# A change to a kernel

A Trainium2 kernel in Tile for eight cores. Each change is traced through the code before it is run; then its result is given, and at the end why.

## The inputs

From the reference program:

~~~python
D_MODEL = 2048
BATCH = 1
SEQ = 256
DEPTH = 1
D_MIX = D_MODEL
D_ATTN = D_MIX // 2
D_SSM = D_MIX - D_ATTN
HEAD_DIM = 128
N_HEADS = D_ATTN // HEAD_DIM
N_KV = 2
HEADS_PER_KV = N_HEADS // N_KV
D_KV = N_KV * HEAD_DIM
CMP_LEN = 32
CMP_STRIDE = 16
CMP_HIDDEN = HEAD_DIM
SEL_BLOCK = 64
N_SELECT = 16
WINDOW = 512
WIN_Q_BLOCK = 128
SEL_Q_BLOCK = 32
N_BUCKETS = 32
MAX_DISTANCE = 128
SSM_GROUP = 16
SSM_GROUPS = D_SSM // SSM_GROUP
SSM_STATE = 64
D_FF = 5632
EPS = 1e-6
N_IN = D_ATTN + 6 * D_KV + 3 * N_HEADS + D_SSM
NEG = -1e30
kernel_name = "hymba_nsa_s5_macaron_block"
~~~

The reference program's inputs, by name, type and shape, before any split over the cores:

~~~text
x: bfloat16 [1, 256, 2048]
ffn1_norm: bfloat16 [1, 2048]
ffn1_w1: bfloat16 [1, 2048, 5632]
ffn1_w3: bfloat16 [1, 2048, 5632]
ffn1_w2: bfloat16 [1, 5632, 2048]
mix_norm: bfloat16 [1, 2048]
w_in: bfloat16 [1, 2048, 3608]
cmp_pe_k: bfloat16 [1, 32, 128]
cmp_w1_k: bfloat16 [1, 4096, 128]
cmp_b1_k: bfloat16 [1, 128]
cmp_w2_k: bfloat16 [1, 128, 128]
cmp_pe_v: bfloat16 [1, 32, 128]
cmp_w1_v: bfloat16 [1, 4096, 128]
cmp_b1_v: bfloat16 [1, 128]
cmp_w2_v: bfloat16 [1, 128, 128]
rel_bias: bfloat16 [32, 8]
ssm_lam_re: bfloat16 [1, 64, 64]
ssm_lam_im: bfloat16 [1, 64, 64]
ssm_log_step: bfloat16 [1, 64]
ssm_b_re: bfloat16 [1, 64, 64, 16]
ssm_b_im: bfloat16 [1, 64, 64, 16]
ssm_c_re: bfloat16 [1, 64, 16, 64]
ssm_c_im: bfloat16 [1, 64, 16, 64]
ssm_d: bfloat16 [1, 1024]
glu_w: bfloat16 [1, 1024, 1024]
glu_b: bfloat16 [1, 1024]
w_out: bfloat16 [1, 2048, 2048]
ffn2_norm: bfloat16 [1, 2048]
ffn2_w1: bfloat16 [1, 2048, 5632]
ffn2_w3: bfloat16 [1, 2048, 5632]
ffn2_w2: bfloat16 [1, 5632, 2048]
final_norm: bfloat16 [2048]
~~~

## The kernel

This version passes the check below. Parts that the changes do not touch are left out, as marked.

~~~python
import math
import ml_dtypes
import numpy as np
import concourse.bass as bass
from concourse import mybir
BF = mybir.dt.bfloat16
HF = mybir.dt.float16
F32 = mybir.dt.float32
ACT = mybir.ActivationFunctionType
ALU = mybir.AluOpType
AX = mybir.AxisListType
MESH = ("core_a", "core_b", "hbm")
NH = 2
T = 256 // NH
EPS = 1e-6
PS = 2.0 ** -6
NEG = -1e30
MAGIC = 12582912.0
GC = math.sqrt(2.0 / math.pi)
L = 8
C = 32
Cn = C // NH
def input_shard_spec():
    col3 = (None, None, MESH)
    return {
        "ffn1_w1": col3, "ffn1_w3": col3, "ffn1_w2": (None, MESH, None),
        "ffn2_w1": col3, "ffn2_w3": col3, "ffn2_w2": (None, MESH, None),
        "mix_norm": (None, MESH), "ffn2_norm": (None, MESH), "final_norm": (MESH,),
        "rel_bias": (None, MESH),
        "ssm_lam_re": (None, MESH, None), "ssm_lam_im": (None, MESH, None),
# ... lines 31 to 35 left out
def _buckets():
    d = np.arange(256)
    nf = np.maximum(d, 1).astype(np.float32)
    large = 16 + (np.log(nf / np.float32(16)) / np.float32(math.log(8.0)) * np.float32(16)).astype(np.int32)
    large = np.minimum(large, 31)
    return np.where(d < 16, d, large)
def _consts():
    idn = np.eye(128, dtype=np.float32)
# ... lines 44 to 54 left out
    b = ml_dtypes.bfloat16
    return idn.astype(b), cst.astype(b), oh.astype(b)
def kernel(tc, ins, outs):
    nc = tc.nc
    V, S, G, PE, Q = nc.vector, nc.scalar, nc.gpsimd, nc.tensor, nc.sync
# ... lines 60 to 63 left out
    oh_d = nc.inline_tensor(oh_np, "oh_tab")
    pid = Q.partition_id()
    pG = pid // 4
    pj = pid % 4
    vG = V.partition_id() // 4
    P = tc.tile_pool
    with P(name="w", bufs=1) as wp, P(name="a", bufs=1) as ap, P(name="tmp", bufs=1) as tp, \
            P(name="psA", bufs=4, space=bass.MemoryType.PSUM) as psA, \
            P(name="psB", bufs=4, space=bass.MemoryType.PSUM) as psB, \
            P(name="dr", bufs=1, space=bass.MemoryType.DRAM) as dp:
        def pa(shape, dt=F32, tag="A"):
            pool = psA if tag == "A" else psB
            return pool.tile(shape, dt, tag=tag, name="ps" + tag)
        hr = range(NH)
        rs = [ap.tile([128, 8, 256], HF, name=f"rs{h}") for h in hr]
        hg = [ap.tile([128, 8, 256], HF, name=f"hg{h}") for h in hr]
        ss1 = [ap.tile([128, 8, 1], F32, name=f"ss1_{h}") for h in hr]
        ss2 = [ap.tile([128, 8, 1], F32, name=f"ss2_{h}") for h in hr]
        ss3 = [ap.tile([128, 8, 1], F32, name=f"ss3_{h}") for h in hr]
        nbs = [(0, 7), (7, 8)]
        kvall = [ap.tile([128, 8, T], HF, name=f"kvall{h}") for h in hr]
        cpall = [ap.tile([128, 8, 2 * nbs[h][1]], F32, name=f"cpall{h}") for h in hr]
        yall = [ap.tile([128, 8, T], BF, name=f"yall{h}") for h in hr]
        aall = [ap.tile([128, 8, T], HF, name=f"aall{h}") for h in hr]
        sall = [ap.tile([128, 8, T], BF, name=f"sall{h}") for h in hr]
        shared = []
        for grp in (rs, hg, ss1, ss2, ss3, kvall, cpall, yall, aall, sall):
            shared += [t[:] for t in grp]
        with tc.collective(replica_groups=[list(range(8))], shared_outs=shared, sems=13 * NH) as cc, \
                tc.manual_schedule():
            semi = [0]
            def send(dst, src, **kw):
                s = cc.sems[semi[0]]
                semi[0] += 1
                inc = cc.remote_dma_broadcast_einops(dst, src, remote_sem=s, **kw)
                cc.wait_inc(s, inc, acquire=[dst])
            def bcast(dst, src):
                f = " ".join("abc"[:len(src.shape) - 1])
                send(dst, src, repeat=f"R p {f} -> S p R {f}")
            def a2a(dst, src):
                send(dst, src, rearrange="R p S f -> S p R f")
            dmas = []
            def ld(o, i, depth=0):
                d = Q.dma_start(out=o, in_=i)
                if depth:
                    tc.add_manual_dep(d.ins, dmas[-depth].ins.name,
                                      mybir.DependencyInfo(mybir.DependencyClass.Sync, mybir.DependencyReason.DATA),
                                      reason="load queue depth")
                dmas.append(d)
            idb = ap.tile([128, 128], BF, name="idb")
            idf = ap.tile([128, 128], F32, name="idf")
            idh = ap.tile([128, 128], HF, name="idh")
            onesf = ap.tile([128, 128], F32, name="onesf")
            onesb = ap.tile([128, 1], BF, name="onesb")
            mhalf = ap.tile([128, 2], F32, name="mhalf")
            cst = ap.tile([128, 297], BF, name="cst")
            jb = cst[:, 0:128]
            xoT = ap.tile([128, 2, 256], F32, name="xoT")
            h1 = ap.tile([128, 2, 256], F32, name="h1")
            R1 = ap.tile([128, 256], F32, name="R1")
            hid1 = ap.tile([128, 6, 256], HF, name="hid1")
            wu = wp.tile([128, 16, 128], BF, name="wu")
            wkv = wp.tile([128, 16, 128], BF, name="wkv")
            wc = wp.tile([128, 16, 67], BF, name="wc")
            wq = wp.tile([128, 16, 128], BF, name="wq")
            ep_ctx = P(name="early", bufs=1)
            ep = ep_ctx.__enter__()
            xr = ep.tile([128, 2, 2048], BF, name="xr")
            g1r = ep.tile([16, 128], BF, name="g1r")
            b1b = ap.tile([128, 2], BF, name="b1b")
            cw2 = ap.tile([128, 2, 128], BF, name="cw2")
            gm = ap.tile([128, 2, 2], BF, name="gm")
            gfb = ap.tile([128, 256], BF, name="gfb")
            lam = ep.tile([128, 2, 4], BF, name="lam")
            lsb = ep.tile([128, 4], BF, name="lsb")
            bcz = ep.tile([128, 2, 4, 2, 16], BF, name="bcz")
            cl = ep.tile([128, 2, 2, 64], BF, name="cl")
            dcol = ap.tile([128, 2], BF, name="dcol")
            rb = ap.tile([33, 1], BF, name="rb")
            ohb = ep.tile([33, 512], BF, name="ohb")
            xo = ep.tile([128, 2, 256], BF, name="xo")
# ... lines 145 to 148 left out
            G.memset(rb[:], NEG)
            xv = ins["x"][0].rearrange("(a p) c -> p a c", p=128)
            def w13_tiles(sfx):
                return (wp.tile([128, 16, 768], BF, name="w13a" + sfx, tag="w13a"),
                        wp.tile([128, 16, 640], BF, name="w13b" + sfx, tag="w13b"))
            def w13_loads(w, n1, n3):
                v1 = ins[n1][0].rearrange("(j p) c -> p j c", p=128)
                v3 = ins[n3][0].rearrange("(j p) c -> p j c", p=128)
                res = [[], []]
                for kc in range(4):
                    ks = slice(kc * 4, kc * 4 + 4)
                    res[0].append([(w[0][:, ks, 0:384], v1[:, ks, 0:384]), (w[0][:, ks, 384:768], v3[:, ks, 0:384])])
                    res[1].append([(w[1][:, ks, 0:320], v1[:, ks, 384:704]), (w[1][:, ks, 384:640], v3[:, ks, 384:640])])
                res[1][0].insert(0, (w[1][:, :, 320:384], v3[:, :, 640:704]))
                return res
            def wsl(w, k, i, b):
                if i < 3:
                    return w[0][:, k, b * 384 + i * 128:b * 384 + i * 128 + 128]
                if i < 5:
                    return w[1][:, k, b * 384 + (i - 3) * 128:b * 384 + (i - 3) * 128 + 128]
                return w[1][:, k, 256:384]
            def w2_tiles(sfx):
                return [wp.tile([128, 2048], BF, name=f"w2_{i}{sfx}", tag=f"w2_{i}") for i in range(6)]
            def w2_load(w2, nm, depth):
                for i in range(6):
                    n = 128 if i < 5 else 64
                    ld(w2[i][0:n, :], ins[nm][0, i * 128:i * 128 + n, :], depth)
            w13 = w13_tiles("x")
            l1 = w13_loads(w13, "ffn1_w1", "ffn1_w3")
            w2 = w2_tiles("x")
            def small(o, i):
                G.dma_start(out=o, in_=i)
            for a, nm in enumerate(("re", "im")):
                small(lam[:, a, :], ins["ssm_lam_" + nm][0].rearrange("(m two) p -> (two p) m", two=2))
            for two in range(2):
                sl = slice(64 * two, 64 * two + 64)
                small(lsb[sl, :], ins["ssm_log_step"][0].rearrange("(m two) -> two m", two=2)[two, :].partition_broadcast(64))
            for two in range(2):
                sl = slice(64 * two, 64 * two + 64)
                for a, nm in enumerate(("re", "im")):
                    small(bcz[sl, a, :, two, :], ins["ssm_b_" + nm][0].rearrange("(m two) p h -> two p m h", two=2)[two])
            small(rb[0:32, :], ins["rel_bias"][:, :])
            small(ohb[:], oh_d[:, :])
            small(dcol[:, 0:1], ins["ssm_d"].rearrange("o f -> f o"))
            small(dcol[:, 1:2], ins["glu_b"].rearrange("o f -> f o"))
            for a, nm in enumerate(("mix_norm", "ffn2_norm")):
                small(gm[:, a, :], ins[nm][0].rearrange("(m p) -> p m", p=128))
            for a, nm in enumerate(("k", "v")):
                small(b1b[:, a:a + 1], ins["cmp_b1_" + nm].rearrange("o f -> f o"))
            ld(idb[:], id_d[:, :])
            ld(g1r[:], ins["ffn1_norm"][0].rearrange("(j p) -> j p", p=128))
            ld(xr[:, :, 0:512], xv[:, :, 0:512])
            ld(xr[:, :, 512:1024], xv[:, :, 512:1024])
            ld(cst[:], cst_d[:, :])
            for kc in range(4):
                for o, i in l1[0][kc]:
                    ld(o, i, 4)
                if kc < 2:
                    ld(xr[:, :, (kc + 2) * 512:(kc + 3) * 512], xv[:, :, (kc + 2) * 512:(kc + 3) * 512], 3)
                if kc == 1:
                    for a, nm in enumerate(("re", "im")):
                        clv = ins["ssm_c_" + nm][0].rearrange("g h p -> (g h) p")
                        ld(cl[:, a, :, :], clv.unsqueeze(1).broadcast_to([128, 2, 64]), 3)
            for kc in range(4):
                for o, i in l1[1][kc]:
                    ld(o, i, 4)
            ld(xo[:], xv[:, :, bass.ds(pid * 256, 256)], 3)
            for a, nm in enumerate(("k", "v")):
                ld(cw2[:, a, :], ins["cmp_w2_" + nm][0], 3)
            ld(gfb[:], ins["final_norm"][:].partition_broadcast(128), 3)
            w2_load(w2, "ffn1_w2", 3)
            win = ins["w_in"][0].rearrange("(j p) c -> p j c", p=128)
            for q_ in range(2):
                ks = slice(8 * q_, 8 * q_ + 8)
                ld(wu[:, ks, :], win[:, ks, bass.ds(2584 + pid * 128, 128)], 3)
            for q_ in range(2):
                ks = slice(8 * q_, 8 * q_ + 8)
                ld(wkv[:, ks, :], win[:, ks, bass.ds(1536 + pj * 256 + pG * 128, 128)], 3)
            ld(wc[:, :, 0:32], win[:, :, bass.ds(1024 + pG * 128 + pj * 32, 32)], 3)
            ld(wc[:, :, 32:64], win[:, :, bass.ds(1280 + pG * 128 + pj * 32, 32)], 3)
            ld(wc[:, :, 64:67], win[:, :, bass.ds(2560 + pid * 3, 3)], 3)
            for q_ in range(2):
                ks = slice(8 * q_, 8 * q_ + 8)
                ld(wq[:, ks, :], win[:, ks, bass.ds(pid * 128, 128)], 3)
            def rstd_from(ssq, n):
                ms = tp.tile([128, n], F32, name="ms", tag="ms", bufs=2)
                V.tensor_scalar(ms[:], ssq, PS * PS / 2048.0, PS * PS * EPS, ALU.mult, ALU.add)
                r = tp.tile([128, n], F32, name="rs", tag="rs", bufs=2)
                G.tensor_tensor(r[:], ms[:], mhalf[:, 0:n], op=ALU.pow)
                return r
            def bcast_rows(r, n, R, c0):
                ps = pa([128, n * 128], F32)
                for i in range(n):
                    dg = tp.tile([128, 128], F32, name="dg", tag="dg", bufs=2)
                    V.tensor_scalar(dg[:], idf[:], r[:, i:i + 1], None, ALU.mult)
                    PE.matmul(ps[:, i * 128:(i + 1) * 128], onesf[:], dg[:], start=True, stop=True)
                S.copy(R[:, c0:c0 + n * 128], ps[:])
            def hid_evict(psg, psu, Rg, Ru, dst, n, w):
                g_ = tp.tile([128, 256], F32, name="g_", tag="g_", bufs=2)
                V.tensor_tensor(g_[0:n, 0:w], psg, Rg, op=ALU.mult)
                th = tp.tile([128, 256], F32, name="th", tag="th", bufs=2)
                S.activation(th[0:n, 0:w], g_[0:n, 0:w], ACT.Tanh, scale=0.5)
                u_ = tp.tile([128, 256], F32, name="u_", tag="u_", bufs=2)
                V.scalar_tensor_tensor(u_[0:n, 0:w], psu, PS, Ru, ALU.mult, ALU.mult)
                V.scalar_tensor_tensor(g_[0:n, 0:w], th[0:n, 0:w], 1.0, g_[0:n, 0:w], ALU.add, ALU.mult)
                V.tensor_tensor(dst, g_[0:n, 0:w], u_[0:n, 0:w], op=ALU.mult)
# ... lines 255 to 258 left out
            g1 = ap.tile([128, 16], F32, name="g1")
            V.tensor_scalar(g1[:], g1ps[:], PS, None, ALU.mult)
            xT = ep.tile([128, 16, 256], HF, name="xT")
            def xtrans(c):
                for kq in (2 * c, 2 * c + 1):
                    ps = pa([128, 2, 256], BF)
                    for k in range(2):
                        for tt in range(2):
                            PE.transpose(ps[:, k, tt * 128:tt * 128 + 128], xr[:, tt, (kq * 2 + k) * 128:(kq * 2 + k + 1) * 128], idb[:])
                    if kq % 2 == 0 or c >= 2:
                        V.tensor_tensor(xT[:, kq * 2:kq * 2 + 2, :], ps[:],
                                        g1[:, kq * 2:kq * 2 + 2].unsqueeze(2).broadcast_to([128, 2, 256]), op=ALU.mult)
                    else:
                        for k in range(2):
                            S.activation(xT[:, kq * 2 + k, :], ps[:, k, :], ACT.Copy, scale=g1[:, kq * 2 + k:kq * 2 + k + 1])
            sq0 = tp.tile([128, 2], F32, name="sq0")
            R0 = R1
            def xstats():
                for tt in range(2):
                    junk = ep.tile([128, 2048], BF, name="junk", tag="jk")
                    S.activation(junk[:], xr[:, tt, :], ACT.Square, accum_out=sq0[:, tt:tt + 1])
                return rstd_from(sq0[:], 2)
            def up1(accs, tiles, ks, korder=True):
                def mm(k, a_, i):
                    for b in range(2 if i < 5 else 1):
                        PE.matmul(a_[:, b * 256:(b + 1) * 256], wsl(w13, k, i, b), xT[:, k, :],
                                  start=(k == 0 and b == 0), stop=(k == 15 and (b == 1 or i == 5)))
                if korder:
                    for k in ks:
                        for a_, i in zip(accs, tiles):
                            mm(k, a_, i)
                else:
                    for a_, i in zip(accs, tiles):
                        for k in ks:
                            mm(k, a_, i)
            def hid1_evict(a_, i):
                if i < 5:
                    hid_evict(a_[:, 0:256], a_[:, 256:512], R0[:], R0[:], hid1[:, i, :], 128, 256)
                else:
                    hid_evict(a_[0:64, 0:256], a_[64:128, 0:256], R0[0:64, :], R0[64:128, :], hid1[0:64, 5, :], 64, 256)
            dcf = ap.tile([128, 2], F32, name="dcf")
            H = ap.tile([128, 384], BF, name="H")
            cmask = ap.tile([128, 15], F32, name="cmask")
            A = ap.tile([128, 2, 9, 4], F32, name="Apow")
            Gn = ap.tile([128, 2, 9, 128], BF, name="Gn")
            ET = ap.tile([128, 2, 8, 128], BF, name="ET")
            Kd = ap.tile([128, 8, 128], BF, name="Kd")
            cosR = ap.tile([128, NH, 4, Cn], F32, name="cosR")
            sO = ap.tile([128, 2, NH, 4, Cn], F32, name="sO")
            rho = ap.tile([128, 2, 4, Cn], F32, name="rho")
            gmf = ap.tile([128, 2, 2], F32, name="gmf")
            def prep():
                def t4(name, n=4):
                    return ep.tile([128, n], F32, name=name)
                lamf = ep.tile([128, 2, 4], F32, name="lamf")
# ... lines 314 to 320 left out
                magn = ep.tile([128, 9, 4], F32, name="magn")
                V.tensor_tensor(magn[:], zz[:].unsqueeze(1).broadcast_to([128, 9, 4]), cst[:, 256:265].unsqueeze(2).broadcast_to([128, 9, 4]), op=ALU.mult)
                S.activation(magn[:], magn[:], ACT.Exp)
                tz, e1, e2 = t4("tz"), t4("e1"), t4("e2")
                S.activation(tz[:], zz[:], ACT.Tanh, scale=0.5)
                mult = cst[:, 256:297].unsqueeze(2).broadcast_to([128, 41, 4])
                vv = ep.tile([128, 41, 4], F32, name="vv")
                V.tensor_tensor(vv[:], thn[:].unsqueeze(1).broadcast_to([128, 41, 4]), mult, op=ALU.mult)
                trig = ep.tile([128, 3, 41, 4], F32, name="trig")
                rnd = ep.tile([128, 41, 4], F32, name="rnd")
                for a, (sc, of) in enumerate(((1.0, 0.0), (1.0, 0.25), (0.5, 0.0))):
                    va = ep.tile([128, 41, 4], F32, name="va", tag="va", bufs=2)
# ... lines 333 to 361 left out
                Bb = ep.tile([128, 2, 4, 32], F32, name="Bb")
                bt = ep.tile([128, 4, 32], F32, name="bt")
                frb = fre[:].unsqueeze(2).broadcast_to([128, 4, 32])
                fib = fim[:].unsqueeze(2).broadcast_to([128, 4, 32])
                for a in range(2):
                    V.tensor_tensor(Bb[:, a], bf_[:, a], frb, op=ALU.mult)
                    V.tensor_tensor(bt[:], bf_[:, 1 - a], fib, op=ALU.mult)
                    V.tensor_tensor(Bb[:, a], Bb[:, a], bt[:], op=(ALU.subtract if a == 0 else ALU.add))
                Bbb = ep.tile([128, 2, 128], BF, name="Bbb")
                V.tensor_copy(Bbb[:], Bb[:].rearrange("p a m x -> p a (m x)"))
                yield
                Cm = ep.tile([128, 2, 4, 32], F32, name="Cm")
                for a in range(2):
                    ps = pa([128, 128], BF)
                    PE.transpose(ps[:], cl[:, a, :, :].rearrange("p t x -> p (t x)"), idb[:])
                    V.tensor_tensor(Cm[:, a].rearrange("p m x -> p (m x)"), ps[:], cst[:, 128:256], op=ALU.mult)
                Cn2 = ep.tile([128, 4, 32], F32, name="Cn2")
                V.tensor_scalar(Cn2[:], Cm[:, 1], -1.0, None, ALU.mult)
                En = ep.tile([128, 2, 8, 128], BF, name="En", tag="jk")
                def cpow(E, dst, n0, n, X, nch, tg, conj=False):
                    for q0 in range(n0, n, nch):
                        q1 = min(n, q0 + nch)
                        shp = [128, q1 - q0, 4, 32]
                        Ar = A[:, 0, q0:q1, :].unsqueeze(3).broadcast_to(shp)
                        Ai = A[:, 1, q0:q1, :].unsqueeze(3).broadcast_to(shp)
                        Xr = X[:, 0].unsqueeze(1).broadcast_to(shp)
                        Xi = X[:, 1].unsqueeze(1).broadcast_to(shp)
                        t1 = ep.tile(shp, F32, name="t1", tag="cp1" + tg)
                        t2 = ep.tile(shp, F32, name="t2", tag="cp2" + tg)
                        d = dst[:, :, q0:q1].rearrange("p a n (m x) -> p a n m x", m=4)
                        E.tensor_tensor(t1[:], Ar, Xr, op=ALU.mult)
                        E.tensor_tensor(t2[:], Ai, Xi, op=ALU.mult)
                        E.tensor_tensor(d[:, 0], t1[:], t2[:], op=ALU.subtract)
                        E.tensor_tensor(t1[:], Ar, Cn2[:].unsqueeze(1).broadcast_to(shp) if conj else Xi, op=ALU.mult)
                        E.tensor_tensor(t2[:], Ai, Xr, op=ALU.mult)
                        E.tensor_tensor(d[:, 1], t1[:], t2[:], op=ALU.subtract if conj else ALU.add)
                cpow(G, Gn, 0, 9, Cm, 3, "b", True)
                yield
                cpow(V, En, 0, 4, Bb, 4, "a")
                yield
                cpow(V, En, 4, 8, Bb, 4, "a")
                yield
                for a in range(2):
                    ps = pa([128, 8, 128], BF)
                    for n in range(8):
                        PE.transpose(ps[:, n, :], En[:, a, n, :], idb[:])
                    S.copy(ET[:, a], ps[:])
                yield
                V.tensor_copy(dcf[:, 0:1], dcol[:, 0:1])
                V.tensor_scalar(dcf[:, 1:2], dcol[:, 1:2], 0.5, None, ALU.mult)
                G.memset(Kd[:], 0.0)
                kps = pa([128, 8, 32], F32, "B")
                for m in range(4):
                    for a in range(2):
                        PE.matmul(kps[32 * m:32 * m + 32, :, :], Bbb[:, a, 32 * m:32 * m + 32],
                                  Gn[:, a, 0:8, 32 * m:32 * m + 32], start=(a == 0), stop=(a == 1), tile_position=(0, 32 * m))
                for m in range(4):
                    V.tensor_copy(Kd[32 * m:32 * m + 32, :, 32 * m:32 * m + 32], kps[32 * m:32 * m + 32, :, :])
                V.scalar_tensor_tensor(Kd[:, 0, :], idf[:], dcf[:, 0:1], Kd[:, 0, :], ALU.mult, ALU.add)
                yield
                for h in hr:
                    jsl = slice(9 + h * Cn, 9 + h * Cn + Cn)
                    V.tensor_copy(cosR[:, h], cosT[:, jsl, :].rearrange("p j m -> p m j"))
                    V.tensor_copy(sO[:, 0, h], sinT[:, jsl, :].rearrange("p j m -> p m j"))
                V.tensor_scalar(sO[:, 1], sO[:, 0], -1.0, None, ALU.mult)
                V.tensor_copy(rho[:], magn[:, 8, :].unsqueeze(1).unsqueeze(3).broadcast_to([128, 2, 4, Cn]))
                V.memset(rho[:, :, :, 0], 0.0)
                yield
            def prep_bias():
                ps = pa([1, 512], F32)
                PE.matmul(ps[:], rb[:], ohb[:], start=True, stop=True)
                wv = ep.tile([1, 512], BF, name="wv")
                S.copy(wv[:], ps[:])
                wvd = dp.tile([1, 512], BF, name="wvd")
                ld(wvd[:], wv[:])
                wva = wvd[:]
                hank = bass.AP(wva.tensor, wva.offset, [[1, 128], [1, 384]])
                ld(H[:], hank)
                yield
                psm = pa([128, 15], F32)
                PE.matmul(psm[:], jb, H[:, 159:384:16], start=True, stop=True)
                V.tensor_scalar(cmask[:], psm[:], -1e29, None, ALU.is_gt)
                yield
                V.tensor_scalar(gmf[:], gm[:], PS, None, ALU.mult)
                for mt in range(2):
                    ps = pa([128, 256], BF)
                    for tt in range(2):
                        PE.transpose(ps[:, tt * 128:tt * 128 + 128], xo[:, tt, mt * 128:mt * 128 + 128], idb[:])
                    S.copy(xoT[:, mt, :], ps[:])
                yield
            def send_norm(h, hres, gidx, ssdst):
                c0 = h * T
                hgs = tp.tile([128, 2, T], HF, name="hgs", tag="hgs", bufs=2)
                V.tensor_tensor(hgs[:], hres[:, :, c0:c0 + T], gmf[:, gidx, :].unsqueeze(2).broadcast_to([128, 2, T]), op=ALU.mult)
                bcast(hg[h][:], hgs[:].rearrange("p m t -> p (m t)"))
                sq = tp.tile([128, 2, T], BF, name="sq", tag="sq", bufs=2)
                S.activation(sq[:], hres[:, :, c0:c0 + T], ACT.Square)
                ps = pa([128, 1], F32, "B")
                for mt in range(2):
                    PE.matmul(ps[:], sq[:, mt, :], onesb[:], start=(mt == 0), stop=(mt == 1))
                sv = tp.tile([128, 1], F32, name="sv", tag="sv", bufs=2)
                V.tensor_copy(sv[:], ps[:])
                bcast(ssdst[:], sv[:])
            def recv_norm(h, ssall, R):
                s = tp.tile([128, 1], F32, name="ssum", tag="ssum", bufs=2)
                V.tensor_reduce(s[:], ssall[:].rearrange("p r f -> p (r f)"), axis=AX.X, op=ALU.add)
                r = rstd_from(s[:], 1)
                bcast_rows(r, 1, R, h * T)
            def evict(i, dst, src):
                if i % 2:
                    V.tensor_copy(dst, src)
                else:
                    S.copy(dst, src)
            def reduce8(h):
                ps = pa([128, 256], F32, "B")
                for r in range(8):
                    PE.matmul(ps[:], idh[:], rs[h][:, r, :], start=(r == 0), stop=(r == 7))
                return ps
            def down1(h):
                sl = slice(h * T, h * T + T)
                accs = [pa([128, 2, 2, T], F32, "B" if h == 0 else "A") for _ in range(4)]
                def mm(b, i, s2, mt):
                    kp = 128 if i < 5 else 64
                    o = (2 * b + s2) * 256 + mt * 128
                    PE.matmul(accs[b][:, s2, mt, :], w2[i][0:kp, o:o + 128], hid1[0:kp, i, sl],
                              start=(i == 0 and s2 == 0 and mt == 0), stop=(i == 5 and s2 == 1 and mt == 1))
                def rows(i, b):
                    for s2 in range(2):
                        for mt in range(2):
                            mm(b, i, s2, mt)
                sd = tp.tile([128, 8, 256], HF, name="sd", tag="sd", bufs=2)
                for i in range(3):
                    for b in range(4):
                        rows(i, b)
                yield
                for b in range(4):
                    rows(3, b)
                yield
                for b in range(4):
                    rows(4, b)
                    rows(5, b)
                    evict(b, sd[:, 2 * b:2 * b + 2, :], accs[b][:].rearrange("p s m t -> p s (m t)"))
                a2a(rs[h][:], sd[:])
                yield
            def finish1(h):
                sl = slice(h * T, h * T + T)
                ps = reduce8(h)
                V.scalar_tensor_tensor(h1[:, :, sl], ps[:].rearrange("p (m t) -> p m t", m=2), 0.25 / PS, xoT[:, :, sl], ALU.mult, ALU.add)
                send_norm(h, h1, 0, ss1[h])
            def run(g, n=1):
                for _ in range(n):
                    next(g)
            pr, pbias = prep(), prep_bias()
            accs0 = [pa([128, 512], F32, "B") for _ in range(3)]
            xtrans(0)
            xtrans(1)
            run(pr)
            up1(accs0, [0, 1, 2], range(0, 4))
            xtrans(2)
            run(pr)
            up1(accs0, [0, 1, 2], range(4, 8))
            xtrans(3)
            r0 = xstats()
            run(pr)
            up1(accs0, [0, 1, 2], range(8, 12))
            run(pr)
            up1(accs0, [0, 1, 2], range(12, 16), False)
            bcast_rows(r0, 2, R0, 0)
            for a_, i in zip(accs0, [0, 1, 2]):
                hid1_evict(a_, i)
            accs1 = [pa([128, 512], F32) for _ in range(3)]
            up1(accs1, [3, 4, 5], range(0, 4))
            run(pr)
            run(pbias, 1)
            up1(accs1, [3, 4, 5], range(4, 10))
            up1(accs1, [3, 4, 5], range(10, 16), False)
            for a_, i in zip(accs1, [3, 4, 5]):
                hid1_evict(a_, i)
            dA, dB = down1(0), down1(1)
            run(dA)
            run(pbias, 2)
            run(dA, 2)
            run(dB, 2)
            finish1(0)
            run(dB, 1)
            run(pr, 3)
            ep_ctx.__exit__(None, None, None)
            lp_ctx = P(name="late", bufs=1)
            lp = lp_ctx.__enter__()
            cw = lp.tile([64, 32, 128], BF, name="cw", tag="cw")
            peT = lp.tile([64, 2, 32], BF, name="peT")
            glw = lp.tile([128, 8, 128], BF, name="glw")
            wo = lp.tile([128, 16, 256], BF, name="wo", tag="wo")
            G.memset(peT[:], 0.0)
            for a, nm in enumerate(("k", "v")):
                ld(cw[32 * a:32 * a + 32, :, :],
                   ins["cmp_w1_" + nm][0].rearrange("(l d) f -> d l f", d=128)[bass.ds(pj * 32, 32), :, :], 3)
                ld(peT[32 * a:32 * a + 32, a, :],
                   ins["cmp_pe_" + nm][0].rearrange("l d -> d l")[bass.ds(pj * 32, 32), :], 3)
            ld(glw[:], ins["glu_w"][0].rearrange("(j p) c -> p j c", p=128), 3)
            wov = ins["w_out"][0].rearrange("(j p) c -> p j c", p=128)
            for q_ in range(2):
                ld(wo[:, 8 * q_:8 * q_ + 8, :], wov[:, 8 * q_:8 * q_ + 8, :], 3)
            w13n = w13_tiles("y")
            l2 = w13_loads(w13n, "ffn2_w1", "ffn2_w3")
            for gi in range(2):
                for kc in range(4):
                    for o, i in l2[gi][kc]:
                        ld(o, i, 3)
            w2n = w2_tiles("y")
            w2_load(w2n, "ffn2_w2", 3)
            ps = pa([128, 2], F32)
            for l in range(32):
                PE.matmul(ps[:], cw[:, l, :], peT[:, :, l], start=(l == 0), stop=(l == 31))
            pec = lp.tile([128, 2], F32, name="pec")
            V.tensor_copy(pec[:], ps[:])
            uT = lp.tile([128, 256], BF, name="uT")
            qT = lp.tile([128, 256], HF, name="qT")
            U4 = lp.tile([128, 4, 256], BF, name="U4")
            G.memset(U4[:], 0.0)
            kcz = lp.tile([64, 2, 256], HF, name="kcz")
            G.memset(kcz[:], 0.0)
            glg = lp.tile([128, 256], F32, name="glg")
            Zs = lp.tile([128, 2, 4], F32, name="Zs")
            Xs = lp.tile([128, 2, 4, 32], BF, name="Xs")
            kvo = lp.tile([128, 4, 256], HF, name="kvo")
            vtok = lp.tile([128, 2, 2, 128], HF, name="vtok")
            kcT = lp.tile([128, 15], HF, name="kcT")
            hcv = lp.tile([128, 2, 15], HF, name="hcv")
            h2 = lp.tile([128, 2, 256], F32, name="h2")
            R2 = R1
            def gelu2(src, dst, n, w):
                q_ = tp.tile([128, T], F32, name="gq", tag="gq", bufs=2)[:, 0:w]
                S.activation(q_[0:n, :], src, ACT.Square)
                V.tensor_scalar(q_[0:n, :], q_[0:n, :], GC * 0.044715, GC, ALU.mult, ALU.add)
                V.tensor_tensor(q_[0:n, :], q_[0:n, :], src, op=ALU.mult)
                S.activation(q_[0:n, :], q_[0:n, :], ACT.Tanh)
                V.scalar_tensor_tensor(dst, q_[0:n, :], 1.0, src, ALU.add, ALU.mult)
            def proj(h, w, M):
                ps = pa([128, T], F32)
                for k in range(16):
                    PE.matmul(ps[0:M, :], w[:, k, 0:M], hg[h][:, k // 2, (k % 2) * 128:(k % 2) * 128 + 128], start=(k == 0), stop=(k == 15))
                return ps
            def mixer(h):
                c0 = h * T
                sl = slice(c0, c0 + T)
                j0 = h * Cn
                recv_norm(h, ss1[h], R1)
                pu = proj(h, wu, 128)
                V.tensor_tensor(uT[:, sl], pu[:], R1[:, sl], op=ALU.mult)
                for m in range(4):
                    msl = slice(32 * m, 32 * m + 32)
                    if m < 2:
                        V.tensor_copy(U4[msl, m, sl], uT[msl, sl])
                    else:
                        S.copy(U4[msl, m, sl], uT[msl, sl])
                yield
                pc = proj(h, wc, 67)
                V.tensor_tensor(kcz[0:32, 0, sl], pc[0:32, :], R1[0:32, sl], op=ALU.mult)
                V.tensor_tensor(kcz[32:64, 1, sl], pc[32:64, :], R1[32:64, sl], op=ALU.mult)
                V.tensor_tensor(glg[64:67, sl], pc[64:67, :], R1[64:67, sl], op=ALU.mult)
                yield
                pk = proj(h, wkv, 128)
                kvs = lp.tile([128, T], HF, name="kvs", tag="kvs", bufs=2)
# ... lines 626 to 631 left out
                for a in range(2):
                    for i in range(L):
                        for m in range(4):
                            PE.matmul(sps[:, a, m, :], ET[:, a, L - 1 - i, :], U4[:, m, sl].rearrange("p (j i) -> p j i", i=L)[:, :, i],
                                      start=first, stop=(a == 1 and m == 3 and i == L - 1))
                            first = False
                tA = tp.tile([128, 2, 4 * Cn], F32, name="tA", tag="tA", bufs=2)
                tB = tp.tile([128, 2, 4 * Cn], F32, name="tB", tag="tB", bufs=2)
                sv_ = sps[:].rearrange("p a m j -> p a (m j)")
                cb = cosR[:, h].rearrange("p m j -> p (m j)").unsqueeze(1).broadcast_to([128, 2, 4 * Cn])
                s0 = sO[:, 0, h].rearrange("p m j -> p (m j)").unsqueeze(1).broadcast_to([128, 2, 4 * Cn])
                V.tensor_tensor(tA[:], sv_, cb, op=ALU.mult)
                V.tensor_tensor(tB[:], sv_, s0, op=ALU.mult)
# ... lines 645 to 647 left out
                if h > 0:
                    tC = tp.tile([128, 2, 4], F32, name="tC", tag="tC")
                    V.tensor_tensor(tC[:], Zs[:], rho[:, :, :, 1], op=ALU.mult)
                    V.tensor_tensor(t4_[:, :, :, 0], t4_[:, :, :, 0], tC[:], op=ALU.add)
                zt = tp.tile([128, 2, 4 * Cn], F32, name="zt", tag="zt", bufs=2)
# ... lines 653 to 665 left out
                for l in range(32):
                    q0 = 16 * n0 + l
                    PE.matmul(cps[:], cw[:, l, :], kcz[:, :, q0:q0 + 16 * (nb - 1) + 1:16], start=(l == 0), stop=(l == 31))
                cpv = tp.tile([128, 2, nb], F32, name="cpv", tag="cpv", bufs=2)
                V.tensor_tensor(cpv[:], cps[:], pec[:].unsqueeze(2).broadcast_to([128, 2, nb]), op=ALU.add)
                bcast(cpall[h][:], cpv[:].rearrange("p a n -> p (a n)"))
                yield
# ... lines 673 to 676 left out
                for d in range(L):
                    PE.matmul(yps[:, :, d:L], Kd[:, d, :], uv[:, :, 0:L - d], start=(d == 0), stop=False)
                js = max(j0, 1)
                for i in range(L):
# ... lines 681 to 685 left out
                ys = tp.tile([128, T], BF, name="ys", tag="ys", bufs=2)
                gelu2(yps[:].rearrange("p j i -> p (j i)"), ys[:], 128, T)
                bcast(yall[h][:], ys[:])
                yield
                V.tensor_copy(kvo[:, :, sl], kvall[h][:, bass.ds(vG * 4, 4), :])
                psv = pa([128, 2, 128], HF, "B")
                for b in range(2):
                    PE.transpose(psv[:, b, :], kvo[:, 2 * b + 1, sl], idh[:])
# ... lines 694 to 696 left out
                gt = tp.tile([128, 3], F32, name="gt", tag="gt", bufs=2)
# ... lines 698 to 701 left out
                hb_ = H[:, 128 - 128 * h:128 - 128 * h + ns]
                PE.matmul(sp2[:, :, 0:ns], jb, hb_.unsqueeze(1).broadcast_to([128, 2, ns]), start=True, stop=False)
                for b in range(2):
                    PE.matmul(sp2[:, b, 0:ns], qT[:, sl], kvo[:, 2 * b, 0:ns], start=False, stop=(b == 1))
                mx = tp.tile([128, 2], F32, name="mx", tag="mx", bufs=2)
                V.tensor_reduce(mx[:], sp2[:, :, 0:ns], axis=AX.X, op=ALU.max, negate=True)
                sm = tp.tile([128, 2], F32, name="sm", tag="sm", bufs=2)
                pb = lp.tile([128, 2, 256], HF, name="pb", tag="pb", bufs=2)
# ... lines 710 to 714 left out
                dgs = lp.tile([128, 2, 128], HF, name="dgs", tag="dgs", bufs=2)
# ... lines 716 to 723 left out
                pT = lp.tile([128, 2, 2, 128], HF, name="pT", tag="pT", bufs=2)
                S.copy(pT[:, :, 0:h + 1, :], pst[:, :, 0:h + 1, :])
                yield
                hs_ = tp.tile([128, 2, nb], F32, name="chs", tag="chs", bufs=2)
                hsum = tp.tile([128, 2 * nb], F32, name="hsum", tag="hsum", bufs=2)
                V.tensor_reduce(hsum[:], cpall[h][:, bass.ds(vG * 4, 4), :].rearrange("p r f -> p f r"), axis=AX.X, op=ALU.add)
                V.tensor_tensor(hs_[:], hsum[:].rearrange("p (a n) -> p a n", a=2), b1b[:].unsqueeze(2).broadcast_to([128, 2, nb]), op=ALU.add)
                hgl = tp.tile([128, 2 * nb], F32, name="hgl", tag="hgl", bufs=2)
                gelu2(hs_[:].rearrange("p a n -> p (a n)"), hgl[:], 128, 2 * nb)
                V.tensor_scalar(hcv[:, :, n0:n0 + nb], hgl[:].rearrange("p (a n) -> p a n", a=2), 0.5, None, ALU.mult)
                yield
                psk = pa([128, nb], F32)
                PE.matmul(psk[:], cw2[:, 0, :], hcv[:, 0, n0:n0 + nb], start=True, stop=True)
                V.tensor_copy(kcT[:, n0:n0 + nb], psk[:])
                psv2 = pa([15, 128], F32)
                PE.matmul(psv2[0:nn, :], hcv[:, 1, 0:nn], cw2[:, 1, :], start=True, stop=True)
                vcb = lp.tile([15, 128], HF, name="vcb", tag="vcb", bufs=2)
                V.tensor_copy(vcb[0:nn, :], psv2[0:nn, :])
# ... lines 742 to 746 left out
                mxc = tp.tile([128, 1], F32, name="mxc", tag="mxc", bufs=2)
                V.tensor_reduce(mxc[:], psc[:, 0:nn], axis=AX.X, op=ALU.max, negate=True)
                smc = tp.tile([128, 1], F32, name="smc", tag="smc", bufs=2)
                sc_ = tp.tile([128, 15], F32, name="sc_", tag="sc_", bufs=2)
                pcb = tp.tile([128, 15], HF, name="pcb", tag="pcb", bufs=2)
# ... lines 752 to 765 left out
                zt2 = tp.tile([128, T], F32, name="zt2", tag="zt2", bufs=2)
                S.activation(zt2[:], zps[:], ACT.Tanh, bias=dcf[:, 1:2], scale=0.25)
                V.scalar_tensor_tensor(zt2[:], zt2[:], 1.0, ys[:], ALU.add, ALU.mult)
                ssb = lp.tile([128, T], BF, name="ssb", tag="ssb", bufs=2)
                V.tensor_scalar(ssb[:], zt2[:], 0.25, None, ALU.mult)
                bcast(sall[h][:], ssb[:])
                yield
                pstc = pa([15, 128], HF, "B")
                PE.transpose(pstc[0:nn, :], pcb[:, 0:nn], idh[:])
                pcT = tp.tile([15, 128], HF, name="pcT", tag="pcT", bufs=2)
# ... lines 776 to 784 left out
                asb = lp.tile([128, T], HF, name="asb", tag="asb", bufs=2)
# ... lines 786 to 798 left out
            h2t = lp.tile([128, 2, 256], F32, name="h2t")
            def ffn2(h):
# ... lines 801 to 818 left out
                sd = tp.tile([128, 8, 256], HF, name="sd", tag="sd", bufs=2)
                accs = [pa([128, 512], F32, "B") for _ in range(4)]
                def mm(q, i):
                    kp = 128 if i < 5 else 64
                    PE.matmul(accs[q][:], hid1[0:kp, i, sl], w2n[i][0:kp, q * 512:(q + 1) * 512], start=(i == 0), stop=(i == 5))
# ... lines 824 to 833 left out
            def finish2(h):
                ps = reduce8(h)
                V.scalar_tensor_tensor(h2t[:, h, :], ps[:], 0.25 / PS, h2t[:, h, :], ALU.mult, ALU.add)
                sv = tp.tile([128, 1], F32, name="sv3", tag="sv", bufs=2)
                jk = tp.tile([128, 256], F32, name="jk", tag="jk2", bufs=2)
                fs = lp.tile([128, 256], HF, name="fs", tag="fs", bufs=2)
                V.scalar_tensor_tensor(fs[:], h2t[:, h, :], PS, gfb[:], ALU.mult, ALU.mult)
                bcast(fdst[h][:], fs[:])
                S.activation(jk[:], h2t[:, h, :], ACT.Square, accum_out=sv[:])
                bcast(ss3[h][:], sv[:])
                yield
                s = tp.tile([128, 1], F32, name="ssum", tag="ssum", bufs=2)
                V.tensor_reduce(s[:], ss3[h][:].rearrange("p r f -> p (r f)"), axis=AX.X, op=ALU.add)
                r = rstd_from(s[:], 1)
                osb = lp.tile([128, 8, 256], BF, name="osb", tag="cw" if h else "wo")
# ... lines 849 to 856 left out
            order = ("A1 A2 fB A3 A4 A5 A6 B1 A7 A8 B2 B3 A9 A10 B4 A11 A12 B5 A13 A14 B6 A15 B7 A16 B8 B9 B10 B11 "
                     "U0 B12 B13 U1 B14 B15 U2 B16 U3 U4 U5 V0 UD V1 V2 FA V3 V4 FA V5 VD FB FB")
            gens = {"A": mA, "B": mB, "U": ffn2(0), "V": ffn2(1), "FA": finish2(0), "FB": finish2(1)}
            for st in order.split():
                if st == "fB":
                    finish1(1)
                else:
                    run(gens[st] if st in gens else gens[st[0]])
            lp_ctx.__exit__(None, None, None)
~~~

## The check

Each version is built for the chip and then run in the instruction-level simulator with its race detector on. The run must end, and the outputs must be finite and agree with the reference within bounds. A version can fail by a data race, a semaphore race, a deadlock, NaN or inf, wrong values, a read of memory that it has not written, or a refusal by the build. The simulator fills memory that was never written with NaN and refuses most reads of bytes that still belong to an earlier tile. Tile gives a tile its slot at its first write; tiles of one tag take their slots in the order in which the code first writes them, while other ready work may be reordered; a deadlock over slots is found when the kernel is built.

## Change 1, to the kernel above

~~~diff
--- before.py
+++ after.py
@@ -105,6 +105,8 @@
             dmas = []
             def ld(o, i, depth=0):
                 d = Q.dma_start(out=o, in_=i)
+                if depth < 0:
+                    return
                 if depth:
                     tc.add_manual_dep(d.ins, dmas[-depth].ins.name,
                                       mybir.DependencyInfo(mybir.DependencyClass.Sync, mybir.DependencyReason.DATA),
@@ -208,14 +210,14 @@
                 if kc == 1:
                     for a, nm in enumerate(("re", "im")):
                         clv = ins["ssm_c_" + nm][0].rearrange("g h p -> (g h) p")
-                        ld(cl[:, a, :, :], clv.unsqueeze(1).broadcast_to([128, 2, 64]), 3)
+                        ld(cl[:, a, :, :], clv.unsqueeze(1).broadcast_to([128, 2, 64]), -1)
             for kc in range(4):
                 for o, i in l1[1][kc]:
                     ld(o, i, 4)
-            ld(xo[:], xv[:, :, bass.ds(pid * 256, 256)], 3)
+            ld(xo[:], xv[:, :, bass.ds(pid * 256, 256)], -1)
             for a, nm in enumerate(("k", "v")):
-                ld(cw2[:, a, :], ins["cmp_w2_" + nm][0], 3)
-            ld(gfb[:], ins["final_norm"][:].partition_broadcast(128), 3)
+                ld(cw2[:, a, :], ins["cmp_w2_" + nm][0], -1)
+            ld(gfb[:], ins["final_norm"][:].partition_broadcast(128), -1)
             w2_load(w2, "ffn1_w2", 3)
             win = ins["w_in"][0].rearrange("(j p) c -> p j c", p=128)
             for q_ in range(2):
@@ -395,6 +397,7 @@
                         E.tensor_tensor(t1[:], Ar, Cn2[:].unsqueeze(1).broadcast_to(shp) if conj else Xi, op=ALU.mult)
                         E.tensor_tensor(t2[:], Ai, Xr, op=ALU.mult)
                         E.tensor_tensor(d[:, 1], t1[:], t2[:], op=ALU.subtract if conj else ALU.add)
+                G.memset(Kd[:], 0.0)
                 cpow(G, Gn, 0, 9, Cm, 3, "b", True)
                 yield
                 cpow(V, En, 0, 4, Bb, 4, "a")
@@ -409,7 +412,6 @@
                 yield
                 V.tensor_copy(dcf[:, 0:1], dcol[:, 0:1])
                 V.tensor_scalar(dcf[:, 1:2], dcol[:, 1:2], 0.5, None, ALU.mult)
-                G.memset(Kd[:], 0.0)
                 kps = pa([128, 8, 32], F32, "B")
                 for m in range(4):
                     for a in range(2):
@@ -433,10 +435,10 @@
                 wv = ep.tile([1, 512], BF, name="wv")
                 S.copy(wv[:], ps[:])
                 wvd = dp.tile([1, 512], BF, name="wvd")
-                ld(wvd[:], wv[:])
+                G.dma_start(out=wvd[:], in_=wv[:])
                 wva = wvd[:]
                 hank = bass.AP(wva.tensor, wva.offset, [[1, 128], [1, 384]])
-                ld(H[:], hank)
+                G.dma_start(out=H[:], in_=hank)
                 yield
                 psm = pa([128, 15], F32)
                 PE.matmul(psm[:], jb, H[:, 159:384:16], start=True, stop=True)
@@ -522,6 +524,7 @@
             up1(accs0, [0, 1, 2], range(4, 8))
             xtrans(3)
             r0 = xstats()
+            run(pbias)
             run(pr)
             up1(accs0, [0, 1, 2], range(8, 12))
             run(pr)
@@ -532,19 +535,15 @@
             accs1 = [pa([128, 512], F32) for _ in range(3)]
             up1(accs1, [3, 4, 5], range(0, 4))
             run(pr)
-            run(pbias, 1)
             up1(accs1, [3, 4, 5], range(4, 10))
             up1(accs1, [3, 4, 5], range(10, 16), False)
             for a_, i in zip(accs1, [3, 4, 5]):
                 hid1_evict(a_, i)
             dA, dB = down1(0), down1(1)
+            run(pr)
             run(dA)
             run(pbias, 2)
-            run(dA, 2)
-            run(dB, 2)
-            finish1(0)
-            run(dB, 1)
-            run(pr, 3)
+            run(pr, 2)
             ep_ctx.__exit__(None, None, None)
             lp_ctx = P(name="late", bufs=1)
             lp = lp_ctx.__enter__()
@@ -552,6 +551,10 @@
             peT = lp.tile([64, 2, 32], BF, name="peT")
             glw = lp.tile([128, 8, 128], BF, name="glw")
             wo = lp.tile([128, 16, 256], BF, name="wo", tag="wo")
+            U4 = lp.tile([128, 4, 256], BF, name="U4")
+            G.memset(U4[:], 0.0)
+            kcz = lp.tile([64, 2, 256], HF, name="kcz")
+            G.memset(kcz[:], 0.0)
             G.memset(peT[:], 0.0)
             for a, nm in enumerate(("k", "v")):
                 ld(cw[32 * a:32 * a + 32, :, :],
@@ -570,6 +573,10 @@
                         ld(o, i, 3)
             w2n = w2_tiles("y")
             w2_load(w2n, "ffn2_w2", 3)
+            run(dA, 2)
+            run(dB, 2)
+            finish1(0)
+            run(dB, 1)
             ps = pa([128, 2], F32)
             for l in range(32):
                 PE.matmul(ps[:], cw[:, l, :], peT[:, :, l], start=(l == 0), stop=(l == 31))
@@ -577,10 +584,6 @@
             V.tensor_copy(pec[:], ps[:])
             uT = lp.tile([128, 256], BF, name="uT")
             qT = lp.tile([128, 256], HF, name="qT")
-            U4 = lp.tile([128, 4, 256], BF, name="U4")
-            G.memset(U4[:], 0.0)
-            kcz = lp.tile([64, 2, 256], HF, name="kcz")
-            G.memset(kcz[:], 0.0)
             glg = lp.tile([128, 256], F32, name="glg")
             Zs = lp.tile([128, 2, 4], F32, name="Zs")
             Xs = lp.tile([128, 2, 4, 32], BF, name="Xs")
~~~

### Trace

1. The diff, hunk by hunk.
 - `ld`: a negative `depth` returns before the manual dep and before `dmas.append`.
 - `cl`, `xo`, `cw2` and `gfb` loads take depth -1.
 - `G.memset(Kd[:], 0.0)` moves up, ahead of `cpow(G, Gn, ...)`.
 - The `wvd` store and `H` load move from `Q` to `G`.
 - `run(pbias)` moves up, after `xstats`.
 - `run(pr)` is added before `run(dA)`, and `run(pr, 2)` now follows `run(pbias, 2)`. `run(dA, 2)`, `run(dB, 2)`, `finish1(0)` and `run(dB, 1)` move behind the late-pool loads. PSUM tags A and B, `w2_i`, `ep` and `lp` are touched.
 - `U4` and `kcz` are created and zeroed earlier in `lp`.

2. Can `dmas[-depth]` go out of range or name a wrong load? The first depth-4 load comes after `idb`, `g1r`, two `xr` pieces and `cst`, which makes five entries, so index -4 exists. Skipped loads only make the later edges point at older loads. Every edge still points backwards, and the data edges come from the tiles themselves. Closed by the five plain `ld` calls.

3. `Kd` memset: `Kd` is an `ap` tile. Its next writes are the four `V.tensor_copy(Kd[32 * m:...` copies, which come later in the code. The access order is unchanged: memset, copies, `scalar_tensor_tensor`. It is closed by the tile's own write-after-write edges.

4. `wvd` and `H` on `G`: is the DRAM write ordered before the read? The Trainium skill says that two DMAs through one engine are unordered and that a completion semaphore is needed. `hank` is built on `wva.tensor`, the tensor of tile `wvd`, so the access falls under that tile's history whichever queue issues it. The source `wv` is written by `S.copy(wv[:], ps[:])` first. Both are plain copies with no cast, BF to BF, which `G` may issue. No fault is found here.

5. Generator counts. `pbias` has three yields: one run early and two later, the total of before. `prep` was run 1+1+1+1+1+3 = 8 times. It is now 1+1+1+1+1, then `run(pr)`, then `run(pr, 2)`: again 8. The printed part of `prep` has seven yields, after `Bbb`, `Gn`, `En` 0-4, `En` 4-8, `ET`, `Kd` and `rho`. Lines of `prep` are left out. Since the passing version takes eight `next` calls without StopIteration and `cosR` and `rho` from the last section are needed, the eighth call must run the last section. So call 6 is `ET`, call 7 is `Kd` with `kps`, and call 8 is `cosR`/`rho`. `dA` still gets 1+2 and `dB` 2+1.

6. Call 6, `ET`, now precedes `run(dA)`. Its `pa([128, 8, 128], BF)` is 2048 bytes, one tag A bank, used twice. `accs1` held three A banks, and those are read out by `hid1_evict` earlier in the code. So an A bank becomes free without any later instruction.

7. Call 7: which B banks are free? `psB` has `bufs=4`. `accs0` took three B slots, released after the earlier `hid1_evict` loop. `run(dA)` then enters `down1(0)`, with `accs = [pa([128, 2, 2, T], F32, "B" if h == 0 else "A") for _ in range(4)]`. Each is 2*2*128*4 = 2048 bytes, one bank. The first section runs `for i in range(3): for b in range(4): rows(i, b)`, so at i=0 all four accumulators are first written. B occupancy is 4 of 4 when the section yields.

8. When do those four leave? Only after `evict(b, sd[:, 2 * b:2 * b + 2, :], accs[b]...)`, in the third section of `dA`, after `rows(3, b)`, `rows(4, b)` and `rows(5, b)`. That section is run by `run(dA, 2)`, which now stands after `w2_load(w2n, ...)`, well below `run(pr, 2)`.

9. `run(pbias, 2)` comes between: `psm = pa([128, 15], F32)` and two `[128, 256]` BF tiles, all tag A. It needs no B slot.

10. `run(pr, 2)` then begins with call 7: `kps = pa([128, 8, 32], F32, "B")`. It is 8*32*4 = 1024 bytes, padded to a bank, so it is a fifth B tile. Its first write is `PE.matmul(kps[32 * m:...`, m=0, a=0. No B slot is free, so that matmul must wait for a `dA` accumulator to be released.

11. Does anything let a `dA` accumulator go before that matmul? Its release depends on the evict, the evict on the `rows(3..5, b)` matmuls, and those are TensorE instructions written after the `kps` matmuls. The kernel is under `tc.manual_schedule()`, so the written order is the issue order on TensorE. The Trainium skill's page on TensorE says matmuls stay in program order and only LDWEIGHTS is pulled ahead. So `kps` m=0 waits for the release, the release for `rows(3, 0)` and on, and `rows(3, 0)` sits behind `kps` m=0. That is a cycle. The removed order closed it: `run(pr, 3)` stood after `run(dA, 2)` and `run(dB, 1)`, with all of `dA` evicted. Only a scheduler that lifted the `dA` matmuls above the stalled `kps` matmul would escape.

12. `w2n` against `w2`: tag `w2_i` has one slot each. `w2_load(w2n, ...)` is now written before `rows(3..5)` of `dA` and all of `dB`, which read `w2[i]`. The load on `Q` must wait for those reads; does that block TensorE? The matmuls need `hid1` and the old `w2`, not the new load. The waiting load stalls `Q` only. If sends also went out on `Q`, `a2a(rs[0])` would sit behind it, while `reduce8(0)` in `finish1(0)`, ahead of `dB`'s last rows, waits for that send. The printed lines do not show the send's queue, so this stays a possible second cycle.

13. `U4` and `kcz` memsets on `G` in `lp`: they reuse `ep` space. The `ep` readers, those of `xT`, `xr` and `g1r`, `prep` and `pbias`, are all written before `ep_ctx.__exit__`, and `down1` reads `hid1` and `w2`, neither in `ep`. The tile sizes are unchanged. Both still have their zeros before `mixer` writes them, closed by the same-tile write edges.

14. Weighing: the DMA, memset and generator-count changes close. The fifth B tile between the first and second sections of `down1(0)` is met first and is certain in written order; the `w2n` cycle is only possible. The expected result is a slot deadlock on PSUM tag B, found while the kernel is being built. The remaining doubt is whether other ready matmuls may overtake under this schedule.

Verdict before the run: it deadlocks (chance of passing: 12 in 100).

### Result

The version deadlocked.

~~~text
concourse.bass_interp.DeadlockException: Deadlock detected!
Tile psB_774 (needed by I-775, InstMatmult from kernel.py::418) is waiting for a slot of tag 'B' of pool 'psB' (bufs=4); all of that tag's slots are held by psB_707, psB_708, psB_709, psB_710.
If the tiles on a line above must be live at the same time, raise bufs= for their tag or give some of them another tag.
Core 0, ins I-776, InstMatmult from kernel.py::418 deadlocked waiting for instruction I-775, InstMatmult from kernel.py::418 to start in instruction I-776
Core 0, ins I-777, InstMatmult from kernel.py::418 deadlocked waiting for instruction I-776, InstMatmult from kernel.py::418 to start in instruction I-777
Core 0, ins I-781, InstMatmult from kernel.py::418 deadlocked waiting for instruction I-776, InstMatmult from kernels/tile_own_6
~~~

## Trying a fix

Steps 7 to 11 found this: psB_774 is `kps`, I-775 its first matmul, and psB_707 to psB_710 the four `down1(0)` accumulators. I-776 and I-777 queue behind it. Tag A has no holder whose release is written later, so `kps` belongs there.

~~~diff
--- before.py
+++ after.py
@@ -413,5 +413,5 @@
                 V.tensor_copy(dcf[:, 0:1], dcol[:, 0:1])
                 V.tensor_scalar(dcf[:, 1:2], dcol[:, 1:2], 0.5, None, ALU.mult)
-                kps = pa([128, 8, 32], F32, "B")
+                kps = pa([128, 8, 32], F32)
                 for m in range(4):
                     for a in range(2):
~~~

The earlier tag A tiles (`accs1`, the two `ET` banks, `psm` and the `xoT` transposes) all have their readers written before `kps`, and `kps` is copied out before `down1(1)` takes four A banks. The padded size stays one bank. The risk is the hidden cycle of step 12: `w2n` loads waiting on `Q` for later `w2` reads, fatal only if something those reads need sits behind them. Sends likely go through Pool, which favours a pass. Chance of passing: 75 in 100.

The patched version passed the check.

The pass confirms that `kps` on tag A removes the slot cycle, and that the early `w2_load(w2n, ...)` closes no cycle in this build; the patched version was not run on a chip. Which queue carries the sends stays a guess: `send` is printed in full, but the code of `cc.remote_dma_broadcast_einops` is not. The patch cures the fault, adds no dependency of its own beyond tag A's slot waits, and keeps every line of the change. No other printed place needs the same mending.

## Why change 1 failed

The rule comes from the message: a tile waits while all slots of its tag are held. A wait placed on an in-order engine ahead of the work that would free the slot cannot end.

In the original kernel `run(pr, 3)` followed all of `dA`, so no accumulator of `down1(0)` held a tag B slot; the two B tiles of `finish1(0)` are read out by instructions written before `kps`.

On a chip. The build stops while the instructions are being ordered, so no program exists and nothing reaches a chip.

The trace in hindsight. Steps 7 to 11 decided it, and they hold.

Step 5 rests partly on left-out lines of `prep`: the eight calls of the passing version imply one more yield, in the left-out lines, beside the seven printed ones. Step 11 left open whether ready matmuls could overtake; the deadlock settles it for this build, since a `dA` accumulator would have been released if they had. Step 12 left the queue of the sends open. The patched version keeps the early `w2_load(w2n, ...)` and passed, so that possible cycle did not form in this build; the run does not show which queue the sends use.

To carry over. When a generator section that makes a PSUM tile is moved between two sections of another generator, count the slots of that tag still held at that point, and check that their releasing evictions do not depend on matmuls written behind the new tile's first matmul.
